# Pool queue: the per-DMA bookkeeping step of the expert gather and scatter loops moved from a register to a small SBUF tile

A Trainium2 kernel in raw Bass, reviewed for correctness before it was run.

## The reference

~~~python
import math
import jax, jax.numpy as jnp
from jax import lax
import numpy as np
D_MODEL = 1024
BATCH = 1
SEQ = 512
DEPTH = 1
DEC_BATCH = 8
DEC_SEQ = 8
PAST_LEN = 2048
PAGE_SIZE = 128
HEAD_DIM = 64
N_Q_HEADS = 16
N_KV_HEADS = 2
Q_PER_KV = N_Q_HEADS // N_KV_HEADS
WINDOW = 128
ATTN_SCALE = HEAD_DIM ** -0.5
NEG_INF = -1e30
N_BUCKETS = 32
BUCKET_MAX_EXACT = 16
BUCKET_MAX_DIST = 128
CHUNK = 128
N_SG_GROUPS = 4
SG_GROUP_DIM = 128
SG_WIDTH = N_SG_GROUPS * SG_GROUP_DIM
Q_W = N_Q_HEADS * HEAD_DIM
KV_W = N_KV_HEADS * HEAD_DIM
Q_END = Q_W
K_END = Q_END + KV_W
V_END = K_END + KV_W
U_END = V_END + SG_WIDTH
VS_END = U_END + SG_WIDTH
GA_END = VS_END + D_MODEL
IN_W = GA_END + D_MODEL
N_EXPERTS = 64
TOP_K = 8
N_EXPERT_GROUPS = 8
EXPERTS_PER_GROUP = N_EXPERTS // N_EXPERT_GROUPS
TOPK_GROUPS = 4
EXPERT_DIM = 256
SHARED_DIM = 256
ROUTED_SCALE = 2.5
ALPHA = (2 * DEPTH) ** 0.25
BETA = (8 * DEPTH) ** -0.25
LN_EPS = 1e-5
kernel_name = 'hybrid_swa_sink_gmlp_moe_deepnorm_step'
def layer_norm(x, g, b):
    xf = x.astype(jnp.float32)
    mu = jnp.mean(xf, -1, keepdims=True)
    var = jnp.mean(jnp.square(xf - mu), -1, keepdims=True)
    return ((xf - mu) * lax.rsqrt(var + LN_EPS) * g.astype(jnp.float32) + b.astype(jnp.float32)).astype(x.dtype)
def t5_bucket(dist):
    d = jnp.maximum(dist, 0)
    ratio = jnp.maximum(d, 1).astype(jnp.float32) / BUCKET_MAX_EXACT
    large = BUCKET_MAX_EXACT + (jnp.log(ratio) / math.log(BUCKET_MAX_DIST / BUCKET_MAX_EXACT)
                                * (N_BUCKETS - BUCKET_MAX_EXACT)).astype(jnp.int32)
    large = jnp.minimum(large, N_BUCKETS - 1)
    return jnp.where(d < BUCKET_MAX_EXACT, d, large)
def rel_bias(dist, table):
    return jnp.moveaxis(table[t5_bucket(dist)].astype(jnp.float32), -1, 0)
def sink_attend(logits, sink, v, eq):
    sink = sink.astype(jnp.float32)
    m = jnp.maximum(jnp.max(logits, -1, keepdims=True), sink)
    p = jnp.exp(logits - m)
    den = jnp.sum(p, -1, keepdims=True) + jnp.exp(sink - m)
    return jnp.einsum(eq, (p / den).astype(v.dtype), v)
def project(x, w_in, b_in):
    z = x @ w_in + b_in
    q, k, v, u, vs, ga, gb = jnp.split(z, [Q_END, K_END, V_END, U_END, VS_END, GA_END], axis=-1)
    lead = x.shape[:-1]
    q = q.reshape(*lead, N_KV_HEADS, Q_PER_KV, HEAD_DIM)
    k = k.reshape(*lead, N_KV_HEADS, HEAD_DIM)
    v = v.reshape(*lead, N_KV_HEADS, HEAD_DIM)
    return q, k, v, jax.nn.gelu(u), jax.nn.gelu(vs), ga, gb
def attend_prompt(q, k, v, sinks, table):
    B, S = q.shape[:2]
    L = WINDOW
    nb = S // L
    qb = q.reshape(B, nb, L, N_KV_HEADS, Q_PER_KV, HEAD_DIM)
    def band(t):
        tb = t.reshape(B, nb, L, N_KV_HEADS, HEAD_DIM)
        prev = jnp.concatenate([jnp.zeros_like(tb[:, :1]), tb[:, :-1]], axis=1)
        return jnp.concatenate([prev, tb], axis=2)
    kband, vband = band(k), band(v)
    i = jnp.arange(L)[:, None]
    j = jnp.arange(2 * L)[None, :]
    dist = i + L - j
    kpos = jnp.arange(nb)[:, None, None] * L - L + j[None]
    valid = (dist >= 0) & (dist <= WINDOW) & (kpos >= 0)
    bias = rel_bias(dist, table).reshape(N_KV_HEADS, Q_PER_KV, L, 2 * L)
    logits = jnp.einsum('bnqhrd,bnkhd->bnhrqk', qb, kband,
                        preferred_element_type=jnp.float32) * ATTN_SCALE + bias
    logits = jnp.where(valid[None, :, None, None], logits, NEG_INF)
    out = sink_attend(logits, sinks.reshape(1, 1, N_KV_HEADS, Q_PER_KV, 1, 1), vband,
                      'bnhrqk,bnkhd->bnqhrd')
    return out.reshape(B, S, Q_W)
def attend_sample(q, k, v, cache_k, cache_v, sinks, table):
    DB, DS = q.shape[:2]
    W = cache_k.shape[1]
    keys = jnp.concatenate([cache_k, k], axis=1)
    vals = jnp.concatenate([cache_v, v], axis=1)
    kpos = jnp.concatenate([jnp.arange(W) - W, jnp.arange(DS)])
    dist = jnp.arange(DS)[:, None] - kpos[None, :]
    valid = (dist >= 0) & (dist <= WINDOW)
    bias = rel_bias(dist, table).reshape(N_KV_HEADS, Q_PER_KV, DS, W + DS)
    logits = jnp.einsum('bqhrd,bkhd->bhrqk', q, keys,
                        preferred_element_type=jnp.float32) * ATTN_SCALE + bias
    logits = jnp.where(valid, logits, NEG_INF)
    out = sink_attend(logits, sinks.reshape(1, N_KV_HEADS, Q_PER_KV, 1, 1), vals,
                      'bhrqk,bkhd->bqhrd')
    return out.reshape(DB, DS, Q_W), keys[:, -W:], vals[:, -W:]
def spatial_gate_prompt(u, vs, sg_w, sg_b):
    B, S = u.shape[:2]
    nc = S // CHUNK
    vc = vs.reshape(B, nc, CHUNK, N_SG_GROUPS, SG_GROUP_DIM)
    s = jnp.einsum('gij,bnjgc->bnigc', jnp.tril(sg_w), vc) + sg_b.T[:, :, None]
    return (u.reshape(B, S, N_SG_GROUPS, SG_GROUP_DIM) * s.reshape(B, S, N_SG_GROUPS, SG_GROUP_DIM)).reshape(B, S, SG_WIDTH)
def spatial_gate_sample(u, vs, sg_w, sg_b):
    DB, DS = u.shape[:2]
    v4 = vs.reshape(DB, DS, N_SG_GROUPS, SG_GROUP_DIM)
    s = jnp.einsum('gij,bjgc->bigc', jnp.tril(sg_w[:, :DS, :DS]), v4) + sg_b[:, :DS].T[:, :, None]
    return (u.reshape(DB, DS, N_SG_GROUPS, SG_GROUP_DIM) * s).reshape(DB, DS, SG_WIDTH), v4
def moe(x, w_router, router_bias, w_gate_e, w_up_e, w_down_e, w_gate_s, w_up_s, w_down_s):
    shp = x.shape
    t = x.reshape(-1, D_MODEL)
    scores = jax.nn.sigmoid((t @ w_router).astype(jnp.float32))
    sel = scores + router_bias.astype(jnp.float32)
    grp = sel.reshape(-1, N_EXPERT_GROUPS, EXPERTS_PER_GROUP)
    grp_score = jnp.sum(lax.top_k(grp, 2)[0], -1)
    _, top_g = lax.top_k(grp_score, TOPK_GROUPS)
    gmask = jnp.sum(jax.nn.one_hot(top_g, N_EXPERT_GROUPS, dtype=jnp.float32), axis=1)
    emask = jnp.repeat(gmask, EXPERTS_PER_GROUP, axis=1) > 0
    _, top_e = lax.top_k(jnp.where(emask, sel, NEG_INF), TOP_K)
    w_sel = jnp.take_along_axis(scores, top_e, axis=1)
    w_sel = w_sel / jnp.sum(w_sel, -1, keepdims=True) * ROUTED_SCALE
    gates = jnp.sum(jax.nn.one_hot(top_e, N_EXPERTS, dtype=jnp.float32) * w_sel[..., None], axis=1)
    def expert_step(acc, xs):
        wg, wu, wd, g = xs
        h = jax.nn.silu(t @ wg) * (t @ wu)
        return acc + (h @ wd) * g[:, None].astype(t.dtype), None
    routed, _ = lax.scan(expert_step, jnp.zeros_like(t), (w_gate_e, w_up_e, w_down_e, gates.T))
    shared = (jax.nn.silu(t @ w_gate_s) * (t @ w_up_s)) @ w_down_s
    return (routed + shared).reshape(shp)
def merge_residual(x, a, s, ga, gb, lp):
    h = (jax.nn.sigmoid(ga) * (a @ lp['w_proj_a']) + jax.nn.sigmoid(gb) * (s @ lp['w_proj_b'])) @ lp['w_out']
    return layer_norm(ALPHA * x + h, lp['ln1_g'], lp['ln1_b'])
def ffn_residual(x, lp):
    y = moe(x, lp['w_router'], lp['router_bias'], lp['w_gate_e'], lp['w_up_e'], lp['w_down_e'],
            lp['w_gate_s'], lp['w_up_s'], lp['w_down_s'])
    return layer_norm(ALPHA * x + y, lp['ln2_g'], lp['ln2_b'])
def prompt_layer(x, lp, table):
    q, k, v, u, vs, ga, gb = project(x, lp['w_in'], lp['b_in'])
    vs = layer_norm(vs, lp['sg_ln_g'], lp['sg_ln_b'])
    a = attend_prompt(q, k, v, lp['attn_sinks'], table)
    s = spatial_gate_prompt(u, vs, lp['sg_w'], lp['sg_b'])
    x = ffn_residual(merge_residual(x, a, s, ga, gb, lp), lp)
    keep = min(WINDOW, x.shape[1])
    return x, k[:, -keep:], v[:, -keep:]
def sample_layer(x, ck, cv, lp, table):
    q, k, v, u, vs, ga, gb = project(x, lp['w_in'], lp['b_in'])
    vs = layer_norm(vs, lp['sg_ln_g'], lp['sg_ln_b'])
    a, nk, nv = attend_sample(q, k, v, ck, cv, lp['attn_sinks'], table)
    s, v_rows = spatial_gate_sample(u, vs, lp['sg_w'], lp['sg_b'])
    x = ffn_residual(merge_residual(x, a, s, ga, gb, lp), lp)
    return x, nk, nv, v_rows
def setup_inputs(seed: int = 0) -> dict:
    key = jax.random.key(seed)
    ks = jax.random.split(key, 32)
    f32 = jnp.float32
    def nrm(k, shape, scale):
        return jax.random.normal(k, shape, f32) * scale
    win_rows = min(WINDOW, PAST_LEN)
    w_in = nrm(ks[4], (DEPTH, D_MODEL, IN_W), D_MODEL ** -0.5)
    w_in = w_in.at[:, :, K_END:V_END].multiply(BETA)
    return {
        'x_prompt': nrm(ks[0], (BATCH, SEQ, D_MODEL), 1.0),
        'x_sample': nrm(ks[1], (DEC_BATCH, DEC_SEQ, D_MODEL), 1.0),
        'cache_win_k': nrm(ks[2], (DEPTH, DEC_BATCH, win_rows, N_KV_HEADS, HEAD_DIM), 1.0),
        'cache_win_v': nrm(ks[3], (DEPTH, DEC_BATCH, win_rows, N_KV_HEADS, HEAD_DIM), 1.0),
        'rel_bias_table': nrm(ks[7], (N_BUCKETS, N_Q_HEADS), 0.5),
        'w_in': w_in,
        'b_in': nrm(ks[5], (DEPTH, IN_W), 0.02),
        'attn_sinks': nrm(ks[6], (DEPTH, N_Q_HEADS), 0.5),
        'sg_ln_g': 1.0 + nrm(ks[8], (DEPTH, SG_WIDTH), 0.02),
        'sg_ln_b': nrm(ks[9], (DEPTH, SG_WIDTH), 0.02),
        'sg_w': nrm(ks[10], (DEPTH, N_SG_GROUPS, CHUNK, CHUNK), CHUNK ** -0.5),
        'sg_b': 1.0 + nrm(ks[11], (DEPTH, N_SG_GROUPS, CHUNK), 0.1),
        'w_proj_a': nrm(ks[12], (DEPTH, Q_W, D_MODEL), Q_W ** -0.5 * BETA),
        'w_proj_b': nrm(ks[13], (DEPTH, SG_WIDTH, D_MODEL), SG_WIDTH ** -0.5 * BETA),
        'w_out': nrm(ks[14], (DEPTH, D_MODEL, D_MODEL), D_MODEL ** -0.5 * BETA),
        'ln1_g': 1.0 + nrm(ks[15], (DEPTH, D_MODEL), 0.02),
        'ln1_b': nrm(ks[16], (DEPTH, D_MODEL), 0.02),
        'w_router': nrm(ks[17], (DEPTH, D_MODEL, N_EXPERTS), D_MODEL ** -0.5),
        'router_bias': nrm(ks[18], (DEPTH, N_EXPERTS), 0.01),
        'w_gate_e': nrm(ks[19], (DEPTH, N_EXPERTS, D_MODEL, EXPERT_DIM), D_MODEL ** -0.5),
        'w_up_e': nrm(ks[20], (DEPTH, N_EXPERTS, D_MODEL, EXPERT_DIM), D_MODEL ** -0.5),
        'w_down_e': nrm(ks[21], (DEPTH, N_EXPERTS, EXPERT_DIM, D_MODEL), EXPERT_DIM ** -0.5 * BETA),
        'w_gate_s': nrm(ks[22], (DEPTH, D_MODEL, SHARED_DIM), D_MODEL ** -0.5),
        'w_up_s': nrm(ks[23], (DEPTH, D_MODEL, SHARED_DIM), D_MODEL ** -0.5),
        'w_down_s': nrm(ks[24], (DEPTH, SHARED_DIM, D_MODEL), SHARED_DIM ** -0.5 * BETA),
        'ln2_g': 1.0 + nrm(ks[25], (DEPTH, D_MODEL), 0.02),
        'ln2_b': nrm(ks[26], (DEPTH, D_MODEL), 0.02),
    }
def reference(x_prompt, x_sample, cache_win_k, cache_win_v, rel_bias_table, w_in, b_in, attn_sinks,
              sg_ln_g, sg_ln_b, sg_w, sg_b, w_proj_a, w_proj_b, w_out, ln1_g, ln1_b, w_router,
              router_bias, w_gate_e, w_up_e, w_down_e, w_gate_s, w_up_s, w_down_s, ln2_g, ln2_b):
    xp, xs = x_prompt, x_sample
    kp_l, vp_l, ks_l, vs_l, cv_l = [], [], [], [], []
    for l in range(DEPTH):
        lp = {
            'w_in': w_in[l], 'b_in': b_in[l], 'attn_sinks': attn_sinks[l],
            'sg_ln_g': sg_ln_g[l], 'sg_ln_b': sg_ln_b[l], 'sg_w': sg_w[l], 'sg_b': sg_b[l],
            'w_proj_a': w_proj_a[l], 'w_proj_b': w_proj_b[l], 'w_out': w_out[l],
            'ln1_g': ln1_g[l], 'ln1_b': ln1_b[l], 'w_router': w_router[l], 'router_bias': router_bias[l],
            'w_gate_e': w_gate_e[l], 'w_up_e': w_up_e[l], 'w_down_e': w_down_e[l],
            'w_gate_s': w_gate_s[l], 'w_up_s': w_up_s[l], 'w_down_s': w_down_s[l],
            'ln2_g': ln2_g[l], 'ln2_b': ln2_b[l],
        }
        xp, kp, vp = prompt_layer(xp, lp, rel_bias_table)
        xs, nk, nv, cv = sample_layer(xs, cache_win_k[l], cache_win_v[l], lp, rel_bias_table)
        kp_l.append(kp); vp_l.append(vp); ks_l.append(nk); vs_l.append(nv); cv_l.append(cv)
    win_k_prompt = jnp.stack(kp_l)
    win_v_prompt = jnp.stack(vp_l)
    win_k_sample = jnp.stack(ks_l)
    win_v_sample = jnp.stack(vs_l)
    chunk_v_sample = jnp.stack(cv_l)
    return (xp, xs, win_k_prompt, win_v_prompt, win_k_sample, win_v_sample, chunk_v_sample)
_drawn_inputs = setup_inputs
def setup_inputs(seed=0):
    import zlib
    import numpy as np
    out = dict(_drawn_inputs(seed))
    spreads = {}
    factors = {'attn_sinks': 8.0, 'sg_ln_g': 8.63, 'sg_ln_b': 8.442, 'ln2_g': 7.722, 'ln2_b': 7.789}
    for name, (base, spread) in spreads.items():
        noise = np.random.default_rng([zlib.crc32(name.encode()), seed]).standard_normal(out[name].shape)
        drawn = base * np.exp(spread * noise) if base else spread * noise
        out[name] = __import__('jax').numpy.asarray(drawn.astype(out[name].dtype))
    for name, factor in factors.items():
        out[name] = (out[name] * factor).astype(out[name].dtype)
    return out
~~~

## The kernel before

This version passed the check below.

Parts that the change does not touch are left out, as marked.

~~~python
from contextlib import ExitStack
import numpy as np
import concourse.bass as bass
from concourse import mybir
F32 = mybir.dt.float32
BF16 = mybir.dt.bfloat16
I32 = mybir.dt.int32
U32 = mybir.dt.uint32
ALU = mybir.AluOpType
ACT = mybir.ActivationFunctionType
AX = mybir.AxisListType.X
P = 128
NEG_INF = -1e30
TAKEN = -3e38
LN_EPS = 1e-5
BUCKET_EXACT = 16
BUCKET_FAR = 128
UNROLL = 8
WSLOTS = 4
RAW = 4
SB = 256
IDX_AHEAD = 4
# ... lines 23 to 28 left out
        return min(BUCKET_EXACT + int(far), n_buckets - 1)
    out = []
    for d in range(window + 1):
        b = bucket(d)
        if out and out[-1][0] == b:
            out[-1][2] = d
        else:
            out.append([b, d, d])
    return out
def hybrid_layer(nc, A, O):
    SEQ, D = A["x_prompt"].shape[1:]
    NSEQ, DS = A["x_sample"].shape[:2]
    WIN, KVH, HD = A["cache_win_k"].shape[2:]
    NBK, H = A["rel_bias_table"].shape
    G, CH = A["sg_w"].shape[1:3]
    E, _, FE = A["w_gate_e"].shape[1:]
    SGW = G * P
    QPK = H // KVH
    NG = 8
    EPG = E // NG
    TOPG = 4
    SCALE = HD ** -0.5
    ROUTED = 2.5
    ALPHA = 2.0 ** 0.25
    DC = D // P
    TOK = SEQ + NSEQ * DS
    PT = SEQ // P
    TILES = [(t * P, P) for t in range(PT)] + [(SEQ, NSEQ * DS)]
    NT = len(TILES)
    NS = NSEQ * DS
    QE = H * HD
    KE = QE + KVH * HD
    VE = KE + KVH * HD
    UE = VE + SGW
    VSE = UE + SGW
    GAE = VSE + D
    W2 = 2 * WIN
    assert WIN == P and CH == P and HD == 64 and KVH == 2 and DS == 8 and NS == 64 and DC == 8
    PITCH = 3 * WIN
    bias_rows = nc.dram_tensor("bias_rows", (H, P, PITCH), F32, kind="Internal").ap()
    x1_rows = nc.dram_tensor("x1_rows", (TOK, D), F32, kind="Internal").ap()
    y_rows = nc.dram_tensor("y_rows", (TOK + P, D), F32, kind="Internal").ap()
    at = [(nc.sbuf_base + 31) // 32 * 32]
    names = [0]
    def place(name, shape, dt, offset):
        names[0] += 1
        return nc.alloc_sbuf_tensor_at(f"{name}_{names[0]}", shape, dt, offset=offset)
    def nbytes(shape, dt):
        n = 1
        for s in shape[1:]:
            n *= s
        return (n * (2 if dt == BF16 else 4) + 31) // 32 * 32
    def keep(name, shape, dt=F32):
        off = at[0]
        at[0] += nbytes(shape, dt)
        return place(name, shape, dt, off)
    def region(size):
        off = at[0]
        at[0] += size
        return off
    ident = keep("ident", [P, P])
    iota_row = keep("iota_row", [P, P])
    pcol = keep("pcol", [P, 1])
    trash = keep("trash", [P, 1])
    eps = keep("eps", [P, 1])
    before = keep("before", [P, P], BF16)
    ones_b = keep("ones_b", [P, P], BF16)
    tie = keep("tie", [P, NG, NG])
    NB = (GAE + D) // P
    brow = keep("brow", [NB + KVH, P])
    bcol = keep("bcol", [P, NB + KVH])
    kbias = bcol[:, NB:NB + KVH]
    tm_bias = keep("tm_bias", [P, P + SGW])
    sgln = keep("sgln", [P, 2, SGW])
    sgb = keep("sgb", [P, G, P])
    ln_gb = keep("ln_gb", [P, 2, D])
    sink = keep("sink", [P, H])
    sink_row = keep("sink_row", [P, 1])
    table_t = keep("table_t", [H, NBK])
    e_row = keep("e_row", [H, PITCH])
    rbias = keep("rbias", [P, E])
    stat6 = keep("stat6", [P, 2, 6])
    mv = keep("mv", [P, NT, 2])
    std = keep("std", [P, NT])
    rstd = keep("rstd", [P, NT])
    nmr = keep("nmr", [P, NT])
    mx = keep("mx", [P, 4, 4])
    nm = keep("nm", [P, 4, 4])
    sd = keep("sd", [P, 4, 4])
    den = keep("den", [P, 4, 4])
    es = keep("es", [P, 4, 4])
    rden = keep("rden", [P, 4, 4])
    gate_idx = keep("gate_idx", [P, UNROLL, 2])
    idx_u = keep("idx_u", [P, UNROLL], U32)
    most = keep("most", [P, 1], I32)
    wslot_bytes = 3 * DC * FE * 4
    g0 = region(wslot_bytes)
    g_at = [g0]
    def in_g(name, shape, dt=F32):
        off = g_at[0]
        g_at[0] += nbytes(shape, dt)
        return place(name, shape, dt, off)
    vs_sb = in_g("vs", [P, NT, SGW])
    v_sb = in_g("v", [P, NT, KVH * HD])
    kcT = in_g("kcT", [P, NSEQ, KVH, WIN])
    qs = in_g("qs", [P, NSEQ, DC, DS])
    assert g_at[0] - g0 <= wslot_bytes
    c0 = region(max(wslot_bytes, (DC + G) * TOK * 4))
    AT = place("AT", [P, DC, TOK], F32, c0)
    uT = place("uT", [P, G, TOK], F32, c0 + DC * TOK * 4)
    b0 = region(wslot_bytes)
    qT = place("qT", [P, DC, TOK], F32, b0)
    mT = place("mT", [P, DC, TOK], F32, b0)
    i0 = b0 + DC * TOK * 4
    sgw = place("sgw", [P, G, P], F32, i0)
    sgwT = place("sgwT", [P, G, P], F32, i0 + G * P * 4)
    sgs = place("sgs", [NS, G, NS], F32, i0 + 2 * G * P * 4)
    sgsT = place("sgsT", [NS, G, NS], F32, i0 + 2 * G * P * 4 + G * NS * 4)
    assert i0 + 2 * G * P * 4 + 2 * G * NS * 4 <= b0 + wslot_bytes
    h0 = region(RAW * DC * SB * 4)
    raw = [place(f"raw{i}", [P, DC, SB], F32, h0 + i * DC * SB * 4) for i in range(RAW)]
    a0 = region(DC * TOK * 4)
    xT = place("xT", [P, DC, TOK], F32, a0)
    x1T = place("x1T", [P, DC, TOK], F32, a0)
    e0 = region(H * W2 * 4 + KVH * TOK * 4)
    rel = place("rel", [P, H, W2], F32, e0)
    kT = place("kT", [P, KVH, TOK], F32, e0 + H * W2 * 4)
    x1 = place("x1", [P, NT, D], F32, e0)
    assert NT * D * 4 <= H * W2 * 4 + KVH * TOK * 4
    f0 = region(NT * D * 4)
    x_in = place("x_in", [P, NT, D], F32, f0)
    LR = 3
    L = place("L", [P, LR, 4, W2], F32, f0)
    PTs = place("PTs", [P, 2, 4, 2, P], F32, f0 + LR * 4 * W2 * 4)
    assert LR * 4 * W2 * 4 + 2 * 8 * P * 4 <= NT * D * 4
    GA = place("GA", [P, 2, TOK], F32, f0)
    GB = place("GB", [P, 2, TOK], F32, f0 + 2 * TOK * 4)
    TA = place("TA", [P, 2, TOK], F32, f0 + 4 * TOK * 4)
    TB = place("TB", [P, 2, TOK], F32, f0 + 6 * TOK * 4)
# ... lines 168 to 179 left out
    TS = in_j("TS", [P, 2, G, P])
# ... lines 181 to 185 left out
    R = in_j("R", [P, NT, E, 6], BF16)
# ... lines 187 to 222 left out
    bank = [nc.alloc_psum_tensor(f"bank{i}", [P, 512], F32) for i in range(8)]
    def sem(name):
        return nc.alloc_semaphore(name)
# ... lines 226 to 251 left out
    TMB = ("v", "vs")
# ... lines 253 to 262 left out
    BY_ACT = ("k", "q", "u", "ga", "gb")
# ... lines 264 to 277 left out
    UP = PT * (H // 4)
    US = NSEQ // 2
    UA = UP + US
# ... lines 281 to 323 left out
    pt_done = sem("pt_done")
    pv_done = sem("pv_done")
    sg_done = sem("sg_done")
    wo_done_g = sem("wo_done_g")
    x1t_done = sem("x1t_done")
    route_done = sem("route_done")
    pos_done = sem("pos_done")
    sgu_done = sem("sgu_done")
    sht_done = sem("sht_done")
    sdn_done = sem("sdn_done")
    xt_act = sem("xt_act")
    z_act = sem("z_act")
    gelu_act = sem("gelu_act")
    std_act = sem("std_act")
    misc_act = sem("misc_act")
    exp_act = sem("exp_act")
    pt_act = sem("pt_act")
    pv_act = sem("pv_act")
    xn_act = sem("xn_act")
    x1t_act = sem("x1t_act")
    score_act = sem("score_act")
    ssilu_act = sem("ssilu_act")
    sht_act = sem("sht_act")
    sy_act = sem("sy_act")
    fin_act = sem("fin_act")
    dve = sem("dve")
    xt_dve = sem("xt_dve")
    z_dve = sem("z_dve")
    tm_dve = sem("tm_dve")
    stat_dve = sem("stat_dve")
    vsn_dve = sem("vsn_dve")
    misc_dve = sem("misc_dve")
    mx_dve = sem("mx_dve")
    rden_dve = sem("rden_dve")
    pt_dve = sem("pt_dve")
    sg_dve = sem("sg_dve")
    wo_dve = sem("wo_dve")
    nmr_dve = sem("nmr_dve")
    lng_dve = sem("lng_dve")
    x1t_dve = sem("x1t_dve")
    chosen_dve = sem("chosen_dve")
    route_dve = sem("route_dve")
    most_dve = sem("most_dve")
    wgu_in = sems("wgu_in", WSLOTS)
    wd_in = sems("wd_in", WSLOTS)
    xg_in = sems("xg_in", 2)
    y_added = sem("y_added")
    ex_xt = sem("ex_xt")
    ex_gu = sem("ex_gu")
    ex_ht = sem("ex_ht")
    ex_dn = sem("ex_dn")
    ex_list = sem("ex_list")
    xt_by_act = sem("xt_by_act")
    silu_by_act = sem("silu_by_act")
    y_by_act = sem("y_by_act")
    xt_by_dve = sem("xt_by_dve")
    h_by_dve = sem("h_by_dve")
    ht_by_dve = sem("ht_by_dve")
    y_by_dve = sem("y_by_dve")
    hot_by_dve = sem("hot_by_dve")
    sum_by_dve = sem("sum_by_dve")
    idx_by_dve = sem("idx_by_dve")
    over_dve = sem("over_dve")
    over_res = sem("over_res")
    N_CONST = 15
    N_CDMA = 13
    NSB = D // SB
    misc = []
    misc.append([("sg", g) for g in range(G)])
    misc.append([("sgs", g) for g in range(G)])
    for b in range(0, NSEQ, 2):
        misc.append([("kc", b), ("kc", b + 1)])
    misc.append([("kout", 0), ("kout", 1)])
    def dram(ap, offset, pattern):
        return bass.AP(ap.tensor, ap.offset + offset, pattern)
    def expert_weights(e):
        one = bass.ds(e, 1)
        return (A["w_gate_e"][0][one].rearrange("a (p c) f -> p (a c) f", p=P),
                A["w_up_e"][0][one].rearrange("a (p c) f -> p (a c) f", p=P),
                A["w_down_e"][0][one].rearrange("a (p j) n -> p (a j) n", p=P))
    ident_a = ident[:, :]
    block_ctx = ExitStack()
    with block_ctx:
        block = block_ctx.enter_context(nc.Block())
        @block.sync
        def _(sp):
            for t, (a, w) in enumerate(TILES):
                src = A["x_prompt"][0][a:a + w, :] if t < PT else A["x_sample"].rearrange("b s d -> (b s) d")
                sp.dma_start(x_in[0:w, t, :], src).then_inc(x_landed[t], 16)
            def load_block(n):
                if n >= RAW:
                    kind = blocks[n - RAW][0]
                    if kind in TMB:
                        sp.wait_ge(tm_done, 1 + max(g for g, x in enumerate(tms) if x[0] == n - RAW))
                    else:
                        sp.wait_ge(z_done, 1 + max(g for g, x in enumerate(zprods) if x[0] == n - RAW))
                for c0_, src, kc_, w_ in blocks[n][1]:
                    sp.dma_start(raw[n % RAW][:, 0:kc_, c0_:c0_ + w_], src).then_inc(block_in[n % RAW], 16)
            def load_expert(e, u, free=None):
                slot = u % WSLOTS
                if free is not None:
                    sp.wait_ge(ex_gu, free)
                g_, up_, dn_ = expert_weights(e)
                sp.dma_start(wgu[slot][:, 0, :, :], g_).then_inc(wgu_in[slot], 16)
                sp.dma_start(wgu[slot][:, 1, :, :], up_).then_inc(wgu_in[slot], 16)
                if free is not None:
                    sp.wait_ge(ex_dn, free)
                sp.dma_start(wd[slot][:, :, :], dn_).then_inc(wd_in[slot], 16)
            merge_first = zprods[z_merge[0]][0]
            for n in range(len(blocks)):
                if n == merge_first + 4:
                    sp.wait_ge(pool_gated, NT)
                    sp.wait_ge(z_act, act_no[z_merge[0]])
                    for t, (a, w) in enumerate(TILES):
                        src = A["x_prompt"][0][a:a + w, :] if t < PT else A["x_sample"].rearrange("b s d -> (b s) d")
                        sp.dma_start(x1[0:w, t, :], src).then_inc(x_again, 16)
                    sp.wait_ge(out_done, 16 * 3)
                    load_expert(0, 0)
                load_block(n)
                if n == first_wo - 9:
                    sp.wait_ge(misc_dve, 1)
                    sp.dma_start(O["win_k_prompt"][0, 0].rearrange("w h d -> w (h d)"), kout[:, 0, :]).then_inc(out_done_act, 16)
                    sp.dma_start(O["win_k_sample"][0].rearrange("b w h d -> b w (h d)")[:, WIN - DS:WIN, :],
                                 kout[0:NS, 1, :]).then_inc(out_done_act, 16)
                if n == merge_first:
                    sp.wait_ge(tm_dve, NT)
                    sp.dma_start(O["win_v_prompt"][0, 0].rearrange("w h d -> w (h d)"), v_sb[:, PT - 1, :]).then_inc(out_done, 16)
                    sp.dma_start(O["win_v_sample"][0].rearrange("b w h d -> b w (h d)")[:, WIN - DS:WIN, :],
                                 v_sb[0:NS, PT, :]).then_inc(out_done, 16)
# ... lines 453 to 463 left out
            sp.dma_start(swgu[:, 0, :, :], sg_).then_inc(shared_landed, 16)
            sp.dma_start(swgu[:, 1, :, :], su_).then_inc(shared_landed, 16)
            sp.dma_start(swd[:, :, :], sdn_).then_inc(shared_landed, 16)
            sp.wait_ge(y_zeroed, 16)
            load_expert(2, 2)
            for t, (a, w) in enumerate(TILES):
                sp.wait_ge(pool_x1, t + 1)
                sp.dma_start(x1_rows[a:a + w, :], x1[0:w, t, :]).then_inc(x1_written, 16)
            sp.wait_ge(pool_x1, NT)
            for i, nm_ in enumerate(("ln2_g", "ln2_b")):
                sp.dma_start(ln_gb[:, i, :], A[nm_].to_broadcast([P, D])).then_inc(ln_swap, 16)
            for t, (a, w) in enumerate(TILES):
                sp.wait_ge(pool_sy, t + 1)
                sp.dma_start(y_rows[a:a + w, :], sy[0:w, t % 2, :]).then_inc(y_inited[t % 2], 16)
            sp.wait_ge(sdn_done, NT)
            load_expert(3, 3)
            for e in range(WSLOTS, UNROLL):
                load_expert(e, e, e - WSLOTS + 1)
            with sp.Fori(1, E // UNROLL) as i:
                for u in range(UNROLL):
                    load_expert(i * UNROLL + u, u, i * UNROLL + (u - WSLOTS + 1))
            sp.wait_ge(most_dve, 1)
            sp.wait_ge(ex_dn, E)
            most_r = sp.value_load(most[0:1, 0:1], min_val=0, max_val=TOK)
            with sp.If(most_r > P):
                for tile in range(1, NT):
                    with sp.Fori(0, E) as e:
                        done = e + (E * tile)
                        sp.wait_ge(ex_dn, done)
                        g_, up_, dn_ = expert_weights(e)
                        sp.dma_start(wgu[0][:, 0, :, :], g_).then_inc(wgu_in[0], 16)
                        sp.dma_start(wgu[0][:, 1, :, :], up_).then_inc(wgu_in[0], 16)
                        sp.dma_start(wd[0][:, :, :], dn_).then_inc(wd_in[0], 16)
                sp.wait_ge(y_added, 16 * E * NT)
            sp.wait_ge(y_added, 16 * E)
            for t, (a, w) in enumerate(TILES):
                sp.dma_start(x1[0:w, t, :], y_rows[a:a + w, :]).then_inc(y_back[t], 16)
            for t, (a, w) in enumerate(TILES):
                sp.wait_ge(pool_final, t + 1)
                dst = O["y_prompt"][0][a:a + w, :] if t < PT else O["y_sample"].rearrange("b s d -> (b s) d")
                sp.dma_start(dst, x1[0:w, t, :]).then_inc(out_done, 16)
            sp.wait_ge(out_done, 16 * (3 + NT))
            sp.wait_ge(out_done_act, 16 * 4)
        @block.gpsimd
        def _(pool):
            def signal(ins, s, n=[0]):
                ins.then_inc(s, 1)
                return ins
            k = [0]
            def const(ins):
                k[0] += 1
                ins.then_inc(pool_consts, 1)
            const(pool.memset(ident[:], 0.0))
            const(pool.memset(eps[:], LN_EPS))
            const(pool.iota(iota_row[:], [[1, P]], base=0, channel_multiplier=0, allow_small_or_imprecise_dtypes=True))
            const(pool.iota(pcol[:], [[0, 1]], base=0, channel_multiplier=1, allow_small_or_imprecise_dtypes=True))
            const(pool.iota(trash[:], [[0, 1]], base=TOK, channel_multiplier=1, allow_small_or_imprecise_dtypes=True))
            const(pool.memset(before[:], 1.0))
            const(pool.memset(ones_b[:], 1.0))
            const(pool.memset(tie[:], 1.0))
            const(pool.memset(e_row[:], NEG_INF))
            const(pool.memset(rel_n[:], NEG_INF))
            const(pool.memset(sgs[:], 0.0))
            const(pool.memset(mv[:], 1.0))
            n_set = k[0]
            pool.wait_ge(pool_consts, n_set)
            const(pool.affine_select(out=ident[:], in_=ident[:], compare_op=ALU.not_equal, fill=1.0, base=0,
                                     pattern=[[-1, P]], channel_multiplier=1))
            const(pool.affine_select(out=before[:], in_=before[:], compare_op=ALU.is_gt, fill=0.0, base=0,
                                     pattern=[[1, P]], channel_multiplier=-1))
            const(pool.affine_select(out=tie[:], in_=tie[:], compare_op=ALU.is_gt, fill=0.0, base=0,
                                     pattern=[[1, NG], [-1, NG]], channel_multiplier=0))
            assert k[0] == N_CONST
            pool.wait_ge(table_landed, 16)
            ranges = bucket_ranges(NBK, WIN)
            for b, lo, hi in ranges:
                pool.tensor_copy(e_row[:, W2 - 1 - hi:W2 - lo],
                                 table_t[:, b:b + 1].to_broadcast([H, hi - lo + 1])).then_inc(pool_table, 1)
            pool.wait_ge(pool_table, len(ranges))
            src = e_row[:, :]
            pool.dma_start(bias_rows.rearrange("h p n -> h p n"),
                           src.rearrange("h (a n) -> h a n", a=1).to_broadcast([H, P, PITCH])).then_inc(rel_written, 16)
            pool.wait_ge(sgw_landed, 16 * (1 + NSEQ))
            pool.affine_select(out=sgw[:], in_=sgw[:], compare_op=ALU.is_ge, fill=0.0, base=0,
                               pattern=[[0, G], [-1, P]], channel_multiplier=1).then_inc(pool_sg, 1)
            pool.affine_select(out=sgs[:], in_=sgs[:], compare_op=ALU.is_ge, fill=0.0, base=0,
                               pattern=[[0, G], [-1, NS]], channel_multiplier=1).then_inc(pool_sg, 1)
            pool.wait_ge(rel_landed, 16 * 5)
            for b in range(NSEQ):
                pool.tensor_copy(rel_n[:, b, b * DS:(b + 1) * DS], rel_c[:, WIN:WIN + DS]).then_inc(pool_reln, 1)
            def norm(u):
                pool.wait_ge(rden_dve, u + 1)
                if u < UP:
                    lo = WIN if u < 4 else 0
                    n, a = 4, L[:, u % LR, 0:4, lo:W2]
                    w = W2 - lo
                else:
                    n, a, w = 2, L[:, u % LR, 0:2, 0:WIN + NS], WIN + NS
                r = rden[:, u % 4, 0:n].rearrange("p (n a) -> p n a", a=1).to_broadcast([P, n, w])
                pool.tensor_tensor(a, a, r, ALU.mult).then_inc(pool_norm, 1)
            pool.wait_ge(consts_landed, N_CDMA * 16)
            for t, (a, w) in enumerate(TILES):
                pool.wait_ge(vsn_dve, 2 * t + 2)
                pool.tensor_tensor(vs_sb[0:w, t, :], vs_sb[0:w, t, :], sgln[0:w, 1, :], ALU.add).then_inc(pool_vs, 1)
            for u in range(UA):
                norm(u)
            for t, (a, w) in enumerate(TILES):
                pool.wait_ge(sg_dve, t + 1)
                pool.tensor_tensor(uT[:, :, a:a + w], uT[:, :, a:a + w], TS[:, t % 2, :, 0:w], ALU.mult).then_inc(pool_gated, 1)
            for m in range(D // P):
                pool.wait_ge(z_dve, 2 * (m // 2) * 2 + 2 + m % 2 + 1)
                pool.tensor_tensor(mT[:, m, :], TA[:, m % 2, :], TB[:, m % 2, :], ALU.add).then_inc(pool_merged, 1)
            pool.wait_ge(wo_done_g, NT * NSB)
            pool.memset(zero_row[:], 0.0).then_inc(pool_zero, 1)
            pool.wait_ge(pool_zero, 1)
            pool.dma_start(y_rows[TOK:TOK + P, :], zero_row[:]).then_inc(y_zeroed, 16)
            for t, (a, w) in enumerate(TILES):
                pool.wait_ge(lng_dve, t + 1)
                pool.tensor_tensor(x1[0:w, t, :], x1[0:w, t, :], ln_gb[0:w, 1, :], ALU.add).then_inc(pool_x1, 1)
            def shared_y(t):
                w = TILES[t][1]
                pool.wait_ge(sy_act, 2 * (t + 1))
                pool.tensor_tensor(sy[0:w, t % 2, :], sy[0:w, t % 2, :], x1[0:w, t, :], ALU.add).then_inc(pool_sy, 1)
            pool.wait_ge(x1_written, 16 * NT)
            pool.wait_ge(x1t_done, 2 * NT)
            for t, (a, w) in enumerate(TILES):
                pool.tensor_scalar(x1[0:w, t, :], x1[0:w, t, :], ALPHA, None, ALU.mult).then_inc(pool_scaled, 1)
            pool.wait_ge(pool_scaled, NT)
            for t, (a, w) in enumerate(TILES):
                pool.wait_ge(ssilu_act, 2 * (t + 1))
                pool.tensor_tensor(ssilu[0:w, t % 2, :], ssilu[0:w, t % 2, :], sup[0:w, t % 2, :], ALU.mult).then_inc(pool_sh, 1)
                if t >= 1:
                    shared_y(t - 1)
            shared_y(NT - 1)
            pool.wait_ge(x1_written, 16 * NT)
            pool.wait_ge(y_inited[0], 16 * ((NT + 1) // 2))
            pool.wait_ge(y_inited[1], 16 * (NT // 2))
            pool.wait_ge(y_zeroed, 16)
            pool.wait_ge(route_dve, 1)
            bound = pool.to_reg(TOK - 1)
            n_sent = pool.alloc_register("n_sent")
            pool.reg_mov(n_sent, 0)
            def sent():
                pool.reg_add(n_sent, n_sent, 1)
            def gather(e, u, landed=None):
                pool.wait_ge(idx_by_dve, e + 1)
                if landed is not False:
                    pool.wait_ge(ex_xt, e - 1)
                sent()
                pool.indirect_dma_start(out=xg[:, u % 2, :], out_offset=None, in_=x1_rows,
                                        in_offset=bass.IndirectOffsetOnAxis(idx_u[:, u:u + 1], 0),
                                        bounds_check=bound, oob_is_err=False).then_inc(xg_in[u % 2], 16)
            def scatter(e, u, first=False):
                pool.wait_ge(y_by_act, e + 1)
                pool.wait_ge(y_by_dve, e + 1)
                if not first:
                    pool.wait_ge(y_added, 16 * e)
                sent()
                pool.indirect_dma_start(out=y_rows, out_offset=bass.IndirectOffsetOnAxis(idx_u[:, u:u + 1], 0),
                                        in_=ysb[:, u % 2, :], in_offset=None, compute_op=ALU.add).then_inc(y_added, 16)
            pool.memset(xg[:], 0.0).then_inc(pool_posm, 1)
            pool.wait_ge(pool_posm, 1)
            gather(0, 0, False)
            gather(1, 1, False)
            for e in range(UNROLL):
                gather(e + 2, (e + 2) % UNROLL)
                if e >= 1:
                    scatter(e - 1, e - 1, e == 1)
            with pool.Fori(1, E // UNROLL - 1) as i:
                for u in range(UNROLL):
                    gather(i * UNROLL + (u + 2), (u + 2) % UNROLL)
                    scatter(i * UNROLL + (u - 1), (u - 1) % UNROLL)
            for e in range(E - UNROLL, E):
                if e + 2 < E:
                    gather(e + 2, (e + 2) % UNROLL)
                scatter(e - 1, (e - 1) % UNROLL)
            scatter(E - 1, UNROLL - 1)
            pool.wait_ge(y_added, 16 * E)
            most_r = pool.value_load(most[0:1, 0:1], min_val=0, max_val=TOK)
            with pool.If(most_r > P):
                for tile in range(1, NT):
                    with pool.Fori(0, E) as e:
                        n = e + E * tile
                        pool.wait_ge(idx_by_dve, n + 1)
                        pool.wait_ge(ex_xt, n)
                        sent()
                        pool.indirect_dma_start(out=xg[:, 0, :], out_offset=None, in_=x1_rows,
                                                in_offset=bass.IndirectOffsetOnAxis(idx_u[:, 0:1], 0),
                                                bounds_check=bound, oob_is_err=False).then_inc(xg_in[0], 16)
                        pool.wait_ge(y_by_act, n + 1)
                        pool.wait_ge(y_by_dve, n + 1)
                        sent()
                        pool.indirect_dma_start(out=y_rows, out_offset=bass.IndirectOffsetOnAxis(idx_u[:, 0:1], 0),
                                                in_=ysb[:, 0, :], in_offset=None, compute_op=ALU.add).then_inc(y_added, 16)
                        pool.wait_ge(y_added, 16 * n + 16)
            for t, (a, w) in enumerate(TILES):
                pool.wait_ge(lng_dve, NT + t + 1)
                pool.tensor_tensor(x1[0:w, t, :], x1[0:w, t, :], ln_gb[0:w, 1, :], ALU.add).then_inc(pool_final, 1)
        @block.scalar
        def _(act):
            def load(dst, src, s=consts_landed, few=False):
                act.dma_start(dst, src, allow_slow_non_contiguous=few).then_inc(s, 16)
            load(table_t[:], A["rel_bias_table"].rearrange("b h -> h b"), table_landed, few=True)
            load(brow[0:NB, :], A["b_in"].rearrange("a (c p) -> (a c) p", p=P), brow_landed)
            load(brow[NB:NB + KVH, :].rearrange("k (t d) -> k t d", t=2), dram(A["b_in"], QE, [[HD, KVH], [0, 2], [1, HD]]),
                 brow_landed)
            load(tm_bias[:, 0:P], A["b_in"][0:1, KE:VE].to_broadcast([P, P]))
            load(tm_bias[:, P:], A["b_in"][0:1, UE:VSE].to_broadcast([P, SGW]))
# ... lines 672 to 678 left out
            for kv, par in rel_pair:
                r0 = 32 * (2 * par + kv)
                load(sink_row[r0:r0 + 32, :], dram(A["attn_sinks"], kv * QPK + par, [[2, 4], [0, DS], [1, 1]]), few=True)
            act.wait_ge(pool_consts, N_CONST)
            load(sgw[:], A["sg_w"][0].rearrange("g i j -> i g j"), sgw_landed)
            for b in range(NSEQ):
# ... lines 685 to 881 left out
        def _(v):
# ... lines 883 to 913 left out
            for t, (a, w) in enumerate(TILES):
                x_ = vs_sb[0:w, t, :]
                v.tensor_scalar(x_, x_, mv[0:w, t, 0:1], rstd[0:w, t:t + 1], ALU.subtract, ALU.mult).then_inc(vsn_dve, 1)
                v.wait_ge(vsn_dve, 2 * t + 1)
                v.tensor_tensor(x_, x_, sgln[0:w, 0, :], ALU.mult).then_inc(vsn_dve, 1)
            v.wait_ge(rel_landed, 16 * 5)
            v.wait_ge(pool_reln, NSEQ)
            def maxima(u):
# ... lines 922 to 925 left out
                if u < UP:
                    hg, lo, n = u % 4, (WIN if u < 4 else 0), 4
                    for j in range(2):
                        v.scalar_tensor_tensor(L[:, s_, j:4:2, lo:W2],
                                               bank[2 * (u % 2) + j][:, :].rearrange("p (h n) -> p h n", h=2)[:, :, lo:W2], SCALE,
                                               rel[:, 4 * hg + j:4 * hg + 4:2, lo:W2], ALU.mult, ALU.add)\
                         .then_inc(dve, 1)
                        k[0] += 1
                    v.wait_ge(dve, k[0])
                    then(v.tensor_reduce(mx[:, q_, 0:n], L[:, s_, 0:n, lo:W2], AX, ALU.max))
                    then(v.tensor_tensor(mx[:, q_, 0:n], mx[:, q_, 0:n], sink[:, 4 * hg:4 * hg + 4], ALU.max))
                    then(v.tensor_scalar(nm[:, q_, 0:n], mx[:, q_, 0:n], -1.0, None, ALU.mult))
                    v.tensor_tensor(sd[:, q_, 0:n], sink[:, 4 * hg:4 * hg + 4], nm[:, q_, 0:n], ALU.add).then_inc(mx_dve, 1)
                else:
                    b, n = (u - UP) * 2, 2
                    for par in range(2):
                        r = slice(HD * par, HD * par + HD)
                        lg = bank[2 * (u % 2) + par][r, 0:2 * (WIN + NS)].rearrange("p (q n) -> p q n", q=2)
                        v.scalar_tensor_tensor(L[r, s_, 0:2, 0:WIN], lg[:, :, 0:WIN], SCALE,
                                               rel_c[r, 0:WIN].rearrange("p (a n) -> p a n", a=1).to_broadcast([HD, 2, WIN]),
                                               ALU.mult, ALU.add).then_inc(dve, 1)
                        v.scalar_tensor_tensor(L[r, s_, 0:2, WIN:WIN + NS], lg[:, :, WIN:WIN + NS], SCALE,
                                               rel_n[r, b:b + 2, :], ALU.mult, ALU.add).then_inc(dve, 1)
                        k[0] += 2
                    v.wait_ge(dve, k[0])
                    then(v.tensor_reduce(mx[:, q_, 0:n], L[:, s_, 0:n, 0:WIN + NS], AX, ALU.max))
                    then(v.tensor_scalar(mx[:, q_, 0:n], mx[:, q_, 0:n], sink_row[:, 0:1], None, ALU.max))
                    then(v.tensor_scalar(nm[:, q_, 0:n], mx[:, q_, 0:n], -1.0, None, ALU.mult))
                    v.tensor_scalar(sd[:, q_, 0:n], nm[:, q_, 0:n], sink_row[:, 0:1], None, ALU.add).then_inc(mx_dve, 1)
            def over_sum(u):
# ... lines 956 to 992 left out
            for n in z_merge:
# ... lines 994 to 1000 left out
                if m >= 2:
                    v.wait_ge(pool_merged, m - 1)
                v.tensor_tensor(dst[:, m % 2, 0:SEQ], bank[n % 2][:, 0:SEQ], gate[:, m % 2, 0:SEQ], ALU.mult)
                v.tensor_tensor(dst[:, m % 2, SEQ:TOK], bank[2 + n % 2][:, 0:NS], gate[:, m % 2, SEQ:TOK], ALU.mult)\
                 .then_inc(z_dve, 1)
            v.wait_ge(x_again, 16 * NT)
# ... lines 1007 to 1013 left out
            def norm_terms(t, first):
                w = TILES[t][1]
                v.wait_ge(std_act, 1 + first * NT + t + 1)
                then(v.reciprocal(rstd[0:w, t:t + 1], std[0:w, t:t + 1]))
                v.scalar_tensor_tensor(nmr[0:w, t:t + 1], mv[0:w, t, 0:1], -1.0, rstd[0:w, t:t + 1], ALU.mult, ALU.mult)\
                 .then_inc(nmr_dve, 1)
            def gain(t, first, s, base):
                w = TILES[t][1]
                v.wait_ge(s, t + 1)
                v.tensor_tensor(x1[0:w, t, :], x1[0:w, t, :], ln_gb[0:w, 0, :], ALU.mult).then_inc(lng_dve, 1)
            for t, (a, w) in enumerate(TILES):
                for s in range(D // SB):
                    g = t * (D // SB) + s
                    v.wait_ge(wo_done_g, g + 1)
                    v.scalar_tensor_tensor(x1[0:w, t, s * SB:(s + 1) * SB], x1[0:w, t, s * SB:(s + 1) * SB], ALPHA,
                                           bank[4 + g % 2][0:w, 0:SB], ALU.mult, ALU.add).then_inc(wo_dve, 1)
                v.wait_ge(wo_dve, (t + 1) * (D // SB))
                stats(t, 0)
# ... lines 1032 to 1042 left out
            EG = [P, NT, NG, EPG]
# ... lines 1044 to 1057 left out
            for t in range(NT):
                v.tensor_tensor(cmp_b[:, t, :, :], cmp_b[:, t, :, :], tie[:], ALU.mult).then_inc(dve, 1)
                k[0] += 1
            v.wait_ge(dve, k[0])
            then(v.tensor_tensor(cmp_a[:], cmp_a[:], cmp_b[:], ALU.add))
            then(v.tensor_reduce(rank[:], cmp_a[:], AX, ALU.add))
            then(v.tensor_scalar(rank[:], rank[:], float(TOPG), None, ALU.is_lt))
            then(v.tensor_scalar(pen[:], rank[:], 1.0, -NEG_INF, ALU.subtract, ALU.mult))
            bc = lambda a: a.rearrange("p t (g a) -> p t g a", a=1).to_broadcast(EG)
            v4 = lambda a: a.rearrange("p t (g e) -> p t g e", g=NG)
            then(v.tensor_tensor(v4(sel[:]), v4(sel[:]), bc(rank[:]), ALU.mult))
            then(v.tensor_tensor(v4(sel[:]), v4(sel[:]), bc(pen[:]), ALU.add))
            for t in range(NT):
# ... lines 1071 to 1079 left out
            v.tensor_copy(chosen[:], smask[:]).then_inc(chosen_dve, 1)
            then(v.tensor_tensor(gates[:], scores[:], smask[:], ALU.mult))
            then(v.tensor_reduce(wsum[:], gates[:], AX, ALU.add))
            then(v.memset(wsum[NS:P, NT - 1:NT], 1.0))
            then(v.reciprocal(rsum[:], wsum[:]))
            then(v.tensor_tensor(gates[:], gates[:], rsum[:].rearrange("p (t a) -> p t a", a=1).to_broadcast([P, NT, E]), ALU.mult))
            then(v.tensor_scalar(gates[:], gates[:], ROUTED, None, ALU.mult))
            then(v.tensor_copy(R[:, :, :, 3], gates[:]))
            then(v.tensor_tensor(rest[:], gates[:], R[:, :, :, 3], ALU.subtract))
# ... lines 1089 to 1095 left out
            then(v.scalar_tensor_tensor(posm[:], bank[7][:, 0:NT * E].rearrange("p (t e) -> p t e", t=NT), 1.0, smask[:],
                                        ALU.add, ALU.mult))
            then(v.tensor_scalar(posm[:], posm[:], -1.0, None, ALU.add))
            then(v.tensor_scalar(R[:, :, :, 2], posm[:], -1.0, None, ALU.mult))
            then(v.tensor_reduce(mostf[:], bank[7][:, NT * E:NT * E + E], AX, ALU.max))
            v.tensor_copy(most[:], mostf[:]).then_inc(most_dve, 1)
# ... lines 1102 to 1120 left out
            def hidden(e, u):
                v.wait_ge(silu_by_act, e + 1)
                v.scalar_tensor_tensor(hh[:, u % 2, :], bank[2][:, FE:2 * FE], gate_idx[:, u % UNROLL, 1:2], silu[:],
                                       ALU.mult, ALU.mult).then_inc(h_by_dve, 1)
            def ht_evac(e, u):
                v.wait_ge(ex_ht, e + 1)
# ... lines 1127 to 1161 left out
            with v.If(most_r > P):
                for tile in range(1, NT):
                    v.tensor_scalar(R[:, :, :, 2], posm[:], -1.0, float(tile * P), ALU.mult, ALU.add).then_inc(over_dve, 1)
                    v.tensor_scalar(iota_row[:], iota_row[:], float(P), None, ALU.add).then_inc(over_dve, 1)
                    v.wait_ge(over_dve, 2 * tile)
# ... lines 1167 to 1191 left out
        def _(pe):
            mm = pe.matmul
            pe.wait_ge(pool_consts, N_CONST)
            pe.wait_ge(brow_landed, 32)
            pe.transpose(bank[7][:, 0:NB + KVH], brow[:], ident[0:NB + KVH, 0:NB + KVH]).then_inc(bcol_pe, 1)
# ... lines 1197 to 1508 left out
_OUTS = [("y_prompt", (1, 512, 1024)), ("y_sample", (8, 8, 1024)), ("win_k_prompt", (1, 1, 128, 2, 64)),
         ("win_v_prompt", (1, 1, 128, 2, 64)), ("win_k_sample", (1, 8, 128, 2, 64)),
         ("win_v_sample", (1, 8, 128, 2, 64)), ("chunk_v_sample", (1, 8, 8, 4, 128))]
def kernel(**inputs):
# ... lines 1513 to 1518 left out
    for name in inputs:
        a = _np.ascontiguousarray(inputs[name])
        arrays[f"in_{name}_dram"] = a
        A[name] = nc.dram_tensor(f"in_{name}_dram", a.shape, _mybir.dt.from_np(a.dtype), kind="ExternalInput").ap()
    for name, shape in _OUTS:
        O[name] = nc.dram_tensor(f"out_{name}_dram", shape, _mybir.dt.float32, kind="ExternalOutput").ap()
# ... lines 1525 to 1528 left out
~~~

## The change

Every indirect DMA that the Pool queue issues for the experts is preceded by a small step, `sent()`. The step used to add one to a Pool register that nothing read. It now runs a one-column multiply on the Pool engine, from column 0 to column 1 of a new tile `spare`. The tile is set to 1.0 with the other constants, and the constant count rises to match, so the data path stays as it was.

~~~diff
--- before.py
+++ after.py
@@ -89,8 +89,9 @@
     ident = keep("ident", [P, P])
     iota_row = keep("iota_row", [P, P])
     pcol = keep("pcol", [P, 1])
     trash = keep("trash", [P, 1])
+    spare = keep("spare", [P, 2])
     eps = keep("eps", [P, 1])
     before = keep("before", [P, P], BF16)
     ones_b = keep("ones_b", [P, P], BF16)
     tie = keep("tie", [P, NG, NG])
@@ -384,9 +385,9 @@
     sum_by_dve = sem("sum_by_dve")
     idx_by_dve = sem("idx_by_dve")
     over_dve = sem("over_dve")
     over_res = sem("over_res")
-    N_CONST = 15
+    N_CONST = 16
     N_CDMA = 13
     NSB = D // SB
     misc = []
     misc.append([("sg", g) for g in range(G)])
@@ -524,8 +525,9 @@
             const(pool.memset(e_row[:], NEG_INF))
             const(pool.memset(rel_n[:], NEG_INF))
             const(pool.memset(sgs[:], 0.0))
             const(pool.memset(mv[:], 1.0))
+            const(pool.memset(spare[:], 1.0))
             n_set = k[0]
             pool.wait_ge(pool_consts, n_set)
             const(pool.affine_select(out=ident[:], in_=ident[:], compare_op=ALU.not_equal, fill=1.0, base=0,
                                      pattern=[[-1, P]], channel_multiplier=1))
@@ -600,12 +602,10 @@
             pool.wait_ge(y_inited[1], 16 * (NT // 2))
             pool.wait_ge(y_zeroed, 16)
             pool.wait_ge(route_dve, 1)
             bound = pool.to_reg(TOK - 1)
-            n_sent = pool.alloc_register("n_sent")
-            pool.reg_mov(n_sent, 0)
             def sent():
-                pool.reg_add(n_sent, n_sent, 1)
+                pool.tensor_tensor(spare[:, 1:2], spare[:, 0:1], spare[:, 0:1], ALU.mult)
             def gather(e, u, landed=None):
                 pool.wait_ge(idx_by_dve, e + 1)
                 if landed is not False:
                     pool.wait_ge(ex_xt, e - 1)
~~~

## The check

The check is the build for the chip, then a run in the instruction-level simulator with its race detector on. The run must end, and the outputs must be finite and agree with the reference within bounds. The ways it can end:

A. it passes
B. a data race: two accesses to the same memory (SBUF, PSUM or DRAM) that nothing orders, a PSUM bank conflict among them
C. a semaphore race: a wait that different increments can meet, or an increment or clear that is not ordered with a wait and can change what the wait sees
D. deadlock or hang: instructions wait on each other for ever, whether the build finds the cycle, the simulator stops, or the run times out
E. NaN or inf turns up in an output or on the way
F. wrong values: finite, but they differ from the reference by more than the check allows
G. a read of memory that was never written or still holds another tile's data, or an access out of bounds
H. the build refuses the kernel: no space, an operand or instruction that the hardware rules do not allow, or a check of the builder such as low-precision accumulation
I. the chip stops the program with an error

## The review, before the run

**Same-engine accesses to `spare` (the riskiest point).** `sent()` now issues `pool.tensor_tensor(spare[:, 1:2], spare[:, 0:1], spare[:, 0:1], ALU.mult)` with no `then_inc` and no wait of its own. Each call reads column 0 and writes column 1.
- Read-after-write between calls does not occur, since column 1 is never read and column 0 is never written after the memset.
- Write-after-write remains. The normal path issues 64 gathers and 64 scatters, so 128 writes land on the same 4 bytes per partition.
- Between `gather(0, 0, False)` and `gather(1, 1, False)` the only wait is `pool.wait_ge(idx_by_dve, e + 1)`. DVE can meet that without the first multiply having completed. No semaphore proves that pair ordered.
- The order therefore rests on the Pool queue alone. The Trainium skill's GPSIMD Engine Reference says that consecutive Pool instructions are no barrier between the Q7 cores, but core k serves the same 16 partitions of every instruction. Both writes to any byte come from the same core, in order. The hazard that page names is a read of another core's partitions, which does not occur here.
- A detector that demands a completion semaphore for every same-engine overlap would report this pair. One that takes in-order writes of one engine as ordered would not. The visible code does not settle this.

**Initialisation.** `const(pool.memset(spare[:], 1.0))` comes before `n_set = k[0]`, so `pool.wait_ge(pool_consts, n_set)` covers it on the same queue. The first `sent()` is far later. Both columns are written, so no NaN is read. The product is 1.0 for ever, with no drift or overflow.

**Constant counts.** The old list has 12 memsets and iotas plus 3 `affine_select`s, which is 15. The new list has 13 + 3 = 16, and `N_CONST = 16` agrees with `assert k[0] == N_CONST`. The visible waits in `act` and `pe` use `N_CONST`, so they still mean that all constants are done. A literal 15 in an omitted line would release early, but nothing suggests one.

**Semaphores in the loops.** No increment was added or removed in `gather`, `scatter` or the overflow branch. `xg_in`, `y_added`, `idx_by_dve`, `ex_xt`, `y_by_act` and `y_by_dve` keep their counts on every trip. The multiply waits for nothing of its own, so it adds no edge to a cycle.

**Waits before the DMAs.** The waits in `gather` and `scatter` still precede both the multiply and the `indirect_dma_start` on the Pool queue. The queue does not pass a wait, so the DMA stays behind `idx_by_dve`, `ex_xt`, `y_by_act`, `y_by_dve` and `y_added`.

**Register removal.** `n_sent` appears only in its allocation, `reg_mov` and `reg_add`. `bound` and `most_r` are separate. The loops index with `i` and `e`.

**Space and layout.** `keep("spare", [P, 2])` takes 8 bytes, rounded to 32, and moves every later offset by 32. Alignment holds. The visible `keep` tiles come to about 22 KB and the visible regions to about 169 KB, against roughly 208 KB usable. That leaves about 21 KB for the omitted region, so 32 bytes matter only if the layout was full to the last line. Overlays use bases relative to `g0`, `c0`, `b0` and so on, and move together. No other visible tile overlaps `spare`.

**Operand rules.** The multiply has fp32 operands, all in SBUF and starting at partition 0, and does not touch PSUM. It is legal on GpSimd, also inside `Fori` and `If`, as its address is static. Port contention with DVE costs time only.

**Values.** Nothing reads `spare[:, 1:2]`, so the outputs cannot change.

The place that deserves the least trust is the unsignalled repeated write in `sent()`. It is ordered by one engine's queue and by the same cores serving the same partitions, which closes it as a hazard on the machine. What remains is how strict the detector is.

Chances: A 0.56, B 0.36, C 0.01, D 0.02, E 0.005, F 0.01, G 0.01, H 0.02, I 0.005.

Forecast: A.

## The result

The version failed with a data race.

~~~text
RaceCondition: Single-core race (core 0)
WRITE(spare_5_53) without proper synchronization with prior op WRITE(spare_5_53) which is Pool instruction #126, but this WRITE is only synchronized with Pool instructions through #125.
Prior Instruction I-706 :  PL TensorTensor wait:S[idx_by_dve]>=1 out=[dt.float32@spare_5_53_set+1:[[2, 128], [1, 1]]] in=[dt.float32@spare_5_53_set:[[2, 128], [1, 1]], dt.float32@spare_5_53_set:[[2, 128], [1, 1]]] op=AluOpType.mult 
Current Instruction I-709 :  PL TensorTensor wait:S[idx_by_dve]>=2 out=[dt.float32@spare_5_53_set+1:[[2, 128], [1, 1]]] in=[dt.float32@spare_5_53_set:[[2, 128], [1, 1]], dt.float32@spare_5_53_set:[[2, 128], [1, 1]]] op=AluOpType.mult 
~~~

## The repair

A later version passed the same check. Against the failing version:

~~~diff
--- before.py
+++ after.py
@@ -84,19 +84,19 @@
         return place(name, shape, dt, off)
     def region(size):
         off = at[0]
         at[0] += size
         return off
     ident = keep("ident", [P, P])
     iota_row = keep("iota_row", [P, P])
     pcol = keep("pcol", [P, 1])
     trash = keep("trash", [P, 1])
-    spare = keep("spare", [P, 2])
+    spare = keep("spare", [P, 3])
     eps = keep("eps", [P, 1])
     before = keep("before", [P, P], BF16)
     ones_b = keep("ones_b", [P, P], BF16)
     tie = keep("tie", [P, NG, NG])
     NB = (GAE + D) // P
     brow = keep("brow", [NB + KVH, P])
     bcol = keep("bcol", [P, NB + KVH])
     kbias = bcol[:, NB:NB + KVH]
     tm_bias = keep("tm_bias", [P, P + SGW])
@@ -363,18 +363,20 @@
     lng_dve = sem("lng_dve")
     x1t_dve = sem("x1t_dve")
     chosen_dve = sem("chosen_dve")
     route_dve = sem("route_dve")
     most_dve = sem("most_dve")
     wgu_in = sems("wgu_in", WSLOTS)
     wd_in = sems("wd_in", WSLOTS)
     xg_in = sems("xg_in", 2)
     y_added = sem("y_added")
+    gathers_sent = sem("gathers_sent")
+    scatters_sent = sem("scatters_sent")
     ex_xt = sem("ex_xt")
     ex_gu = sem("ex_gu")
     ex_ht = sem("ex_ht")
     ex_dn = sem("ex_dn")
     ex_list = sem("ex_list")
     xt_by_act = sem("xt_by_act")
     silu_by_act = sem("silu_by_act")
     y_by_act = sem("y_by_act")
     xt_by_dve = sem("xt_by_dve")
@@ -597,34 +599,36 @@
                 if t >= 1:
                     shared_y(t - 1)
             shared_y(NT - 1)
             pool.wait_ge(x1_written, 16 * NT)
             pool.wait_ge(y_inited[0], 16 * ((NT + 1) // 2))
             pool.wait_ge(y_inited[1], 16 * (NT // 2))
             pool.wait_ge(y_zeroed, 16)
             pool.wait_ge(route_dve, 1)
             bound = pool.to_reg(TOK - 1)
-            def sent():
-                pool.tensor_tensor(spare[:, 1:2], spare[:, 0:1], spare[:, 0:1], ALU.mult)
+            def sent(n, s, i):
+                if not (isinstance(n, int) and n == 0):
+                    pool.wait_ge(s, n)
+                pool.tensor_tensor(spare[:, i:i + 1], spare[:, 0:1], spare[:, 0:1], ALU.mult).then_inc(s, 1)
             def gather(e, u, landed=None):
                 pool.wait_ge(idx_by_dve, e + 1)
                 if landed is not False:
                     pool.wait_ge(ex_xt, e - 1)
-                sent()
+                sent(e, gathers_sent, 1)
                 pool.indirect_dma_start(out=xg[:, u % 2, :], out_offset=None, in_=x1_rows,
                                         in_offset=bass.IndirectOffsetOnAxis(idx_u[:, u:u + 1], 0),
                                         bounds_check=bound, oob_is_err=False).then_inc(xg_in[u % 2], 16)
             def scatter(e, u, first=False):
                 pool.wait_ge(y_by_act, e + 1)
                 pool.wait_ge(y_by_dve, e + 1)
                 if not first:
                     pool.wait_ge(y_added, 16 * e)
-                sent()
+                sent(e, scatters_sent, 2)
                 pool.indirect_dma_start(out=y_rows, out_offset=bass.IndirectOffsetOnAxis(idx_u[:, u:u + 1], 0),
                                         in_=ysb[:, u % 2, :], in_offset=None, compute_op=ALU.add).then_inc(y_added, 16)
             pool.memset(xg[:], 0.0).then_inc(pool_posm, 1)
             pool.wait_ge(pool_posm, 1)
             gather(0, 0, False)
             gather(1, 1, False)
             for e in range(UNROLL):
                 gather(e + 2, (e + 2) % UNROLL)
                 if e >= 1:
@@ -640,25 +644,25 @@
             scatter(E - 1, UNROLL - 1)
             pool.wait_ge(y_added, 16 * E)
             most_r = pool.value_load(most[0:1, 0:1], min_val=0, max_val=TOK)
             with pool.If(most_r > P):
                 for tile in range(1, NT):
                     with pool.Fori(0, E) as e:
                         n = e + E * tile
                         pool.wait_ge(idx_by_dve, n + 1)
                         pool.wait_ge(ex_xt, n)
-                        sent()
+                        sent(n, gathers_sent, 1)
                         pool.indirect_dma_start(out=xg[:, 0, :], out_offset=None, in_=x1_rows,
                                                 in_offset=bass.IndirectOffsetOnAxis(idx_u[:, 0:1], 0),
                                                 bounds_check=bound, oob_is_err=False).then_inc(xg_in[0], 16)
                         pool.wait_ge(y_by_act, n + 1)
                         pool.wait_ge(y_by_dve, n + 1)
-                        sent()
+                        sent(n, scatters_sent, 2)
                         pool.indirect_dma_start(out=y_rows, out_offset=bass.IndirectOffsetOnAxis(idx_u[:, 0:1], 0),
                                                 in_=ysb[:, 0, :], in_offset=None, compute_op=ALU.add).then_inc(y_added, 16)
                         pool.wait_ge(y_added, 16 * n + 16)
             for t, (a, w) in enumerate(TILES):
                 pool.wait_ge(lng_dve, NT + t + 1)
                 pool.tensor_tensor(x1[0:w, t, :], x1[0:w, t, :], ln_gb[0:w, 1, :], ALU.add).then_inc(pool_final, 1)
         @block.scalar
         def _(act):
             def load(dst, src, s=consts_landed, few=False):
~~~

## Which parts matter

Each of these was run through the same check:

- only the part of the repair at lines 93 to 93 (from `spare = keep("spare", [P, 2])`) of the failing version: failed with a data race, as before
- only the part of the repair at lines 372 to 372 (from `ex_xt = sem("ex_xt")`) of the failing version: failed with a data race, as before
- the repair without its part at lines 93 to 93 (from `spare = keep("spare", [P, 2])`) of the failing version: was refused by the build ("IndexError: slice (Some(2), Some(3), None) for dimension 1 is out of range [0, 2] for [128, 2] /   line 510, in hybrid_layer: @block.gpsimd /   line 635, in _: scatter(e - 1, e - 1, e == 1)")

## Why

**The fault.** `sent()` became an engine instruction that writes memory: `pool.tensor_tensor(spare[:, 1:2], spare[:, 0:1], spare[:, 0:1], ALU.mult)`. It carries no `then_inc`, and no wait between the first two calls shows that the first one has completed. Every call writes the same bytes, column 1 of `spare`. The `reg_add` it replaced touched no SBUF.

**How the message comes about.** The first two calls come from `gather(0, 0, False)` and `gather(1, 1, False)`. `landed` is False in both, so the `ex_xt` wait is skipped. What remains is `pool.wait_ge(idx_by_dve, e + 1)`, which is 1 for the first call and 2 for the second. These are the waits printed on I-706 and I-709.

Both instructions write `spare_5_53_set+1:[[2, 128], [1, 1]]`, one element per row, one past the start. The second wait shows DVE progress only and says nothing about the first multiply.

The `indirect_dma_start` between them increments `xg_in[u % 2]` when the DMA ends. That is not a completion signal of the multiply, and Pool does not wait on it here. The last visible Pool wait on a Pool increment before the first call is `pool.wait_ge(pool_posm, 1)`, after the memset of `xg`. This fits "only synchronized with Pool instructions through #125", with the first multiply as #126. That #125 is this memset is inferred.

Column 0 is not involved. It is set once under `pool_consts` and afterwards only read.

**What removes it.** The new `sent(n, s, i)` waits `pool.wait_ge(s, n)` and adds `.then_inc(s, 1)` to the multiply.
- Gather `e` is preceded by exactly `e` gathers, so `gathers_sent >= e` means that every earlier write to column 1 has completed.
- Scatters also run in index order, so the same holds for `scatters_sent` and column 2.
- Index 0 needs no wait and is skipped.
- In the overflow branch `n = e + E * tile` starts at 64, after 64 gathers and 64 scatters, so the count carries on.

Two columns are used because gathers run ahead of scatters and each chain has its own semaphore. With one column and two separate chains, no visible wait between a gather's write and the scatter's write that follows it next would show the gather's write complete (not run).

This is a real ordering by completion, not a way round the detector.

**What the runs of parts show.**
- Widening `spare` to three columns alone still failed with a data race.
- Declaring the two semaphores alone still failed with a data race.
- The repair without the widening was refused with an IndexError at `scatter(e - 1, e - 1, e == 1)`, because column 2 did not exist.

So the rewritten `sent` and its call sites carry the cure. The widening and the declarations cure nothing alone, but the rewritten code needs them. `N_CONST = 16`, the memset of `spare` and the removal of the register have nothing to do with the fault; the repair leaves them as they were.

**Not settled.** The wait and the increment were not run apart from each other. One report is printed, so it is not shown whether later pairs would also be reported. Those have more waits between them, such as `ex_xt` and `y_added`. Deleting the multiply, whose result nothing visible reads, would also remove the pair of writes (not run).

## On a chip

Harm is unlikely: every call writes 1.0 to bytes that no visible line reads, so even a swapped order of the two writes would change nothing. The Trainium skill's GPSIMD Engine Reference also says that each Q7 core handles its own 16 partitions of every instruction and starts the next one after its share of the last, so the two writes to a byte come from one core. This rests on the code and that page; no chip run is shown.

## The review in hindsight

The review found the exact pair and named the cause, but chose A with B at 0.36. It wrote "No semaphore proves that pair ordered" and later "ordered by one engine's queue and by the same cores serving the same partitions, which closes it as a hazard on the machine". That answers whether a chip would be harmed, while the check runs a race detector. It rightly left open "how strict the detector is"; the leap was to lean towards queue order counting as ordering for the detector after saying "The visible code does not settle this".

The code leaned the other way. Every other visible Pool instruction that writes SBUF carries an increment, through `const(...)` or `.then_inc`. Where Pool touches its own bytes again, a wait stands between, as in `pool.wait_ge(pool_consts, n_set)` and `pool.wait_ge(pool_scaled, NT)`. `sent()` was the lone exception, and no passing line shown offered an unsynchronised overwrite as a precedent. The constant counts, initialisation and values were judged rightly.

## What to carry to other kernels

When a register step is replaced by an engine instruction, treat its output as a buffer with a writer on every call, even if nothing reads it. For two writes by the same engine to the same bytes, matmuls on TensorE apart, look for an increment that shows the first complete and a wait on it before the second, or an explicit drain between them; this detector did not accept Pool queue order in its place here. If two streams of calls each have their own semaphore, check whether they write the same bytes, since each semaphore counts its own stream and may not order it against the other. Judge what the detector will report separately from whether the chip would compute a wrong value.
